# A change to a kernel

A Trainium2 kernel in Tile. Each change is traced through the code before it is run; then its result is given, and at the end why.

## The inputs

From the reference program:

~~~python
D_MODEL = 1024
BATCH = 1
SEQ = 1024
DEPTH = 1
HEAD_DIM = 64
HEADS_PER_GROUP = 8
DILATED_GROUPS = ((128, 1), (512, 4), (2048, 16))
N_GROUPS = len(DILATED_GROUPS)
N_ATTN_HEADS = N_GROUPS * HEADS_PER_GROUP
ATTN_W = N_ATTN_HEADS * HEAD_DIM
ATTN_OUT_W = HEADS_PER_GROUP * HEAD_DIM
BLOCK = 128
REL_BUCKETS = 32
REL_MAX_DISTANCE = 2048
CONV_CHANNELS = D_MODEL
CONV_WIDTH = 31
FFN_HIDDEN = -(-8 * D_MODEL // (3 * 256)) * 256
IN_W = 3 * ATTN_W + 2 * CONV_CHANNELS + 2 * D_MODEL
RMS_EPS = 1e-6
LN_EPS = 1e-5
NEG_INF = -1e30
kernel_name = "hybrid_dilated_attn_conformer_conv_gated_block"
_drawn_inputs = setup_inputs
def setup_inputs(seed: int = 0) -> dict:
    key = jax.random.key(seed)
    ks = jax.random.split(key, 20)
    f32 = jnp.float32
    def nrm(k, shape, scale):
        return jax.random.normal(k, shape, f32) * scale
    def gain(k, shape):
        return 1.0 + 0.05 * jax.random.normal(k, shape, f32)
    return {
        "x": jax.random.normal(ks[0], (BATCH, SEQ, D_MODEL), f32),
        "rel_bias_table": nrm(ks[1], (REL_BUCKETS, N_ATTN_HEADS), 0.2),
        "g_pre_mix": gain(ks[2], (DEPTH, D_MODEL)),
        "w_in": nrm(ks[3], (DEPTH, D_MODEL, IN_W), D_MODEL ** -0.5),
        "b_glu": nrm(ks[4], (DEPTH, 2 * CONV_CHANNELS), 0.02),
        "w_dw": nrm(ks[5], (DEPTH, CONV_WIDTH, CONV_CHANNELS), CONV_WIDTH ** -0.5),
        "b_dw": nrm(ks[6], (DEPTH, CONV_CHANNELS), 0.02),
        "g_conv_ln": gain(ks[7], (DEPTH, CONV_CHANNELS)),
        "b_conv_ln": nrm(ks[8], (DEPTH, CONV_CHANNELS), 0.02),
        "w_conv_out": nrm(ks[9], (DEPTH, CONV_CHANNELS, D_MODEL), CONV_CHANNELS ** -0.5),
        "b_conv_out": nrm(ks[10], (DEPTH, D_MODEL), 0.02),
        "w_attn_out": nrm(ks[11], (DEPTH, ATTN_OUT_W, D_MODEL), ATTN_OUT_W ** -0.5),
        "w_mix_out": nrm(ks[12], (DEPTH, D_MODEL, D_MODEL), D_MODEL ** -0.5),
        "g_post_mix": gain(ks[13], (DEPTH, D_MODEL)),
        "g_pre_ffn": gain(ks[14], (DEPTH, D_MODEL)),
        "w_ffn_in": nrm(ks[15], (DEPTH, D_MODEL, 2 * FFN_HIDDEN), D_MODEL ** -0.5),
        "w_ffn_out": nrm(ks[16], (DEPTH, FFN_HIDDEN, D_MODEL), FFN_HIDDEN ** -0.5),
        "g_post_ffn": gain(ks[17], (DEPTH, D_MODEL)),
    }
def setup_inputs(seed=0):
    import zlib
    import numpy as np
    out = dict(_drawn_inputs(seed))
    spreads = {}
    factors = {'b_glu': 3.046, 'b_conv_ln': 3.637}
    for name, (base, spread) in spreads.items():
        noise = np.random.default_rng([zlib.crc32(name.encode()), seed]).standard_normal(out[name].shape)
        drawn = base * np.exp(spread * noise) if base else spread * noise
        out[name] = __import__('jax').numpy.asarray(drawn.astype(out[name].dtype))
    for name, factor in factors.items():
        out[name] = (out[name] * factor).astype(out[name].dtype)
    return out
~~~

## The kernel

This version passes the check below. Parts that the changes do not touch are left out, as marked.

~~~python
from contextlib import ExitStack
from collections import deque
import math
import concourse.bass as bass
import concourse.tile as tile
from concourse import mybir
from concourse._compat import with_exitstack
F32 = mybir.dt.float32
F32R = mybir.dt.float32r
AF = mybir.ActivationFunctionType
OP = mybir.AluOpType
AX = mybir.AxisListType
T = 1024
D = 1024
KT = 8
H = 512
FF = 2816
FT = FF // 128
TAPS = 31
DILS = (1, 4, 8)
SPAN = 128
NEG = -1e30
RMS_EPS = 1e-6
ROOT = 1 / 32
LN_EPS = 1e-5
RV, RU = 0.42, 0.8
LD, PC = 2, (18, 20, 26)
FIRST = 4
LATE = 1
EARLY = 1
PLAIN = 2
LAST = 5
NSLOT = 41
NRING = 3
NHALF = 12
C_PRE, C_BU, C_BG, C_DW, C_BDW = 0, 8, 16, 24, 24 + 8 * TAPS
C_GLN = C_BDW + 8
C_BLN, C_BCO, C_POST, C_PREF, C_POSTF = (C_GLN + 8 * (i + 1) for i in range(5))
NPAR = C_POSTF + 8
def f(ap):
    return ap.bitcast(F32)
class Build:
    def __init__(self, ctx, tc, aps):
        self.tc, self.nc = tc, tc.nc
        self.__dict__.update(aps)
        self.small = ctx.enter_context(tc.tile_pool(name="small", bufs=1))
        self.pool = ctx.enter_context(tc.tile_pool(name="big", bufs=1))
        self.pctx = None
        self.dram = ctx.enter_context(tc.tile_pool(name="dr", bufs=1, space=bass.MemoryType.DRAM))
# ... lines 50 to 55 left out
    def slot(self, dt=F32, shape=None):
        self.uid += 1
        return self.pool.tile(shape or [128, 1024], dt, tag="b", bufs=NSLOT, name=f"b{self.uid}")
    def ring(self):
        self.uid += 1
        return self.pool.tile([128, 1024], F32, tag="d", bufs=NRING, name=f"d{self.uid}")
    def half(self, dt=F32):
        self.uid += 1
        return self.pool.tile([128, 512], dt, tag="c", bufs=NHALF, name=f"c{self.uid}")
    def banks(self, **tags):
        if self.pctx:
            self.pctx.close()
        self.pctx = ExitStack()
        self.uid += 1
        self.psum = self.pctx.enter_context(self.tc.tile_pool(
            name=f"ps{self.uid}", bufs=1, space=bass.MemoryType.PSUM, reuse_waits="tile"))
        self.tags = tags
    def bank(self, tag="g"):
        self.uid += 1
        return self.psum.tile([128, 512], F32, tag=tag, bufs=self.tags[tag], name=f"p{self.uid}")
    def tiny(self, n, tag, bufs):
        self.uid += 1
        return self.small.tile([128, n], F32, tag=tag, bufs=bufs, name=f"{tag}{self.uid}")
    def bg(self, g):
        e = [g, 0]
        self.gens.append(e)
        return e
    ticks, conv_sums = 0, False
    def later(self, n, step):
        self.plan.setdefault(self.ticks + n, []).append(step)
    def tick(self):
        self.ticks += 1
        for step in self.plan.pop(self.ticks, ()):
            step()
        if self.ticks % self.PIECE == 0 and self.pieces:
            self.one_piece()
        for e in list(self.gens):
# ... lines 93 to 100 left out
    def beat(self):
        if self.fine is None:
            return
        self.credit += self.RATE
        while self.credit >= 1 and self.fine is not None:
            self.credit -= 1
            if next(self.fine, self) is self:
                self.fine = None
    T, sums = None, None
    def first_sums(self, e):
        while self.T is None:
            next(e[0])
        self.sums = e
    def finish(self, e):
        if e in self.gens:
            for _ in e[0]:
                pass
            self.gens.remove(e)
    PIECE = 3
    def one_piece(self):
        self.pieces.popleft()[1]()
    def flush(self, i):
        while any(p[0] <= i for p in self.pieces):
            self.one_piece()
    def load_ahead(self, i):
        while self.sent < min(len(self.jobs), i + 1):
            j = self.sent
            src, n, kind = self.jobs[j]
            self.raw[j] = self.ring() if kind == "row1" else self.slot()
            self.nc.sync.dma_start(self.raw[j][:, :n], src)
            self.sent += 1
    def part(self, i, c):
        nc = self.nc
        n = self.jobs[i][1]
        s = slice(c * n // 2, (c + 1) * n // 2)
        if c == 0:
            self.hl[i] = (self.slot(F32R), self.slot(F32R))
        hi, lo = self.hl[i]
        r = self.raw[i]
        nc.scalar.copy(hi[:, s], r[:, s])
        (nc.vector if c == 0 else self.wsplit).tensor_tensor(lo[:, s], r[:, s], f(hi[:, s]), op=OP.subtract)
        if c == 1:
            del self.raw[i]
    def both(self, x):
        hi, lo = self.slot(F32R), self.slot(F32R)
        self.nc.scalar.copy(hi, x)
        self.wsplit.tensor_tensor(lo, x, f(hi), op=OP.subtract)
        return hi, lo
# ... lines 149 to 182 left out
    def queue_split(self, i):
        while self.queued < min(self.sent, i + 1):
            j = self.queued
            if self.jobs[j][2] == "row2":
                for c in range(3):
                    self.pieces.append((j, lambda j=j, c=c: self.quarters(j, c)))
            elif self.jobs[j][2] != "row1":
                for c in range(2):
                    self.pieces.append((j, lambda j=j, c=c: self.part(j, c)))
            self.queued += 1
    ahead = 0
    def weights(self, i):
        J = self.jobs
        def after(j):
            j += 1
            while j + 1 < len(J) and J[j + 1][2] in ("second", "row2"):
                j += 1
            return j
        j = after(i - 1) if i == 0 or J[i][2] not in ("second", "row2") else i
        j = after(j)
        j += self.ahead
# ... lines 204 to 207 left out
    def timed(self, now, then, load, split):
        self.load_ahead(now[-1])
        self.queue_split(now[-1])
        self.flush(now[-1])
        self.plan.setdefault(self.ticks + load, []).append(lambda: self.load_ahead(then[-1]))
        self.plan.setdefault(self.ticks + split, []).append(lambda: self.queue_split(then[-1]))
        return [self.hl.pop(i) for i in now]
    def pair(self, i):
        J = self.jobs
# ... lines 217 to 220 left out
        todo = [(1, lambda: self.quarters(i, 3)), (8, lambda: self.quarters(i, 4)), (10, lambda: self.quarters(i, 5))]
        if n < len(J) and J[n][2] == "row1":
            todo += [(LD, lambda: self.load_ahead(n + 1))]
            todo += [(k, lambda c=c: self.quarters(n + 1, c)) for c, k in enumerate(PC)]
# ... lines 225 to 247 left out
    def prod(self, ps, w, rhs, first, last):
        nc = self.nc
        hi, lo = w
        for kt in range(4):
            a, b = rhs[kt]
            s = slice(kt * 128, (kt + 1) * 128)
            nc.tensor.matmul(ps, hi[:, s], a, start=first and kt == 0, stop=False, skip_group_check=True)
            nc.tensor.matmul(ps, hi[:, s], b, start=False, stop=False, skip_group_check=True)
            nc.tensor.matmul(ps, lo[:, s], a, start=False, stop=kt == 3, skip_group_check=True)
            self.tick()
    def winograd(self, W, T, f11, f12, f21, f22):
        nc = self.nc
        X, Z = self.bank(), self.bank()
# ... lines 261 to 265 left out
        Z = x1 = None
        self.prod(X, W["S2"], T["T2"], False, False)
        nc.scalar.copy(x2, X)
        V = self.bank()
# ... lines 270 to 284 left out
        V = x2 = None
# ... lines 286 to 289 left out
    def quarter_sums(self, B, blocks):
        nc = self.nc
        T = {n: [] for n in ("T1", "T2", "T3", "T4")}
        T["B11"], T["B21"], T["B22"] = blocks
        def keep(name, x):
            x = self.split(x, H)
            T[name].append((x[:, :H], x[:, H:]))
# ... lines 297 to 339 left out
    def consts(self):
        nc = self.nc
        self.ident = self.small.tile([128, 128], F32, name="ident")
        nc.gpsimd.dma_start(self.ident, self.p_ident)
        tab = self.small.tile([33, 24], F32, name="tab")
# ... lines 345 to 347 left out
        self.vx = [self.small.tile([128, 66], F32R, name=f"vx{i}") for i in range(4)]
        for x in self.vx:
            nc.gpsimd.memset(f(x[:, 64:]), 0.0)
        self.mean_col = self.small.tile([128, 1], F32, name="mean_col")
        nc.vector.memset(self.mean_col, 1.0 / D)
        self.eps_rms = self.small.tile([128, 1], F32, name="eps_rms")
        nc.vector.memset(self.eps_rms, RMS_EPS)
        self.eps_ln = self.small.tile([128, 1], F32, name="eps_ln")
# ... lines 356 to 358 left out
    def col(self, c):
        return self.par[:, c:c + 1]
    def bias_lines(self):
        nc = self.nc
        self.rep = []
        def load(g):
            oh = self.slot()
            nc.sync.dma_start(oh[0:33, :384], self.p_onehot[g])
            return oh
        nxt = load(0)
        yield 10
        for g in range(3):
# ... lines 371 to 376 left out
            line = self.dram.tile([8, 384], F32, name=f"line{g}")
            nc.sync.dma_start(line, oh[64:72, :384])
            rep = self.dram.tile([8, 128, 384], F32, name=f"rep{g}")
# ... lines 380 to 384 left out
    def bias_tile(self, g, hp):
        nc = self.nc
        bt = self.half()
        rep = self.rep[g]
        base = rep.offset + 2 * hp * 128 * 384
        nc.sync.dma_start(bt.rearrange("p (h c) -> p h c", h=2),
                          bass.AP(tensor=rep.tensor, offset=base + 127,
                                  ap=[[383, 128], [128 * 384, 2], [1, 256]]))
        return bt
    def start(self, jobs):
# ... lines 395 to 400 left out
        self.gains = self.small.tile([128, 8], F32, name="gains")
# ... lines 402 to 415 left out
        self.par = self.small.tile([128, NPAR], F32, name="par")
        nc.gpsimd.dma_start(self.par, self.p_par)
        banks = [[self.bank() for _ in range(2)] for _ in range(n)]
        W = [(self.slot(F32R), self.slot(F32R)) for _ in range(n)]
        self.hH, self.hL, acc = [], [], None
        def weight_parts(i, kt):
            s = slice(kt * 128, (kt + 2) * 128)
            wh, wl = W[i]
            nc.scalar.copy(wh[:, s], self.raw[jobs[i]][:, s])
            nc.vector.tensor_tensor(wl[:, s], self.raw[jobs[i]][:, s], f(wh[:, s]), op=OP.subtract)
        def square(kt):
            q = self.slot()
            nc.scalar.activation(q, xs[kt], AF.Square)
            if acc is not None:
                nc.vector.tensor_tensor(q, q, acc, op=OP.add)
            return q
        weight_parts(0, 0)
        for kt in range(KT):
# ... lines 434 to 442 left out
            if kt:
                acc = square(kt - 1)
            self.hH.append(hi)
            self.hL.append(lo)
        acc = square(KT - 1)
# ... lines 448 to 453 left out
        for kt in range(KT):
            s = slice(kt * 128, (kt + 1) * 128)
            for i in range(n):
                for a, b in ((W[i][0], self.hH), (W[i][0], self.hL), (W[i][1], self.hH)):
                    for hf in range(2):
                        nc.tensor.matmul(banks[i][hf], a[:, s], b[kt][:, hf * H:(hf + 1) * H],
                                         start=kt == 0 and a is W[i][0] and b is self.hH,
                                         stop=kt == KT - 1 and a is W[i][1])
                self.tick()
            if kt == KT - 3:
# ... lines 464 to 489 left out
    def h_rhs(self, hf):
        s = slice(hf * H, (hf + 1) * H)
        return lambda kt: (self.hH[kt][:, s], self.hL[kt][:, s])
    def gate_out(self, j, sg, hf, ps, raw):
        nc = self.nc
        s = sg[:, hf * H:(hf + 1) * H]
        if raw:
            nc.vector.tensor_tensor(s, ps, self.rs[:, hf * H:(hf + 1) * H], op=OP.mult)
            ps = s
        nc.scalar.activation(s, ps, AF.Sigmoid, bias=self.col(C_BG + j))
    def glu_out(self, j, sg, hf, ps, raw):
        nc = self.nc
        s = sg[:, hf * H:(hf + 1) * H]
        if raw:
            t = self.half()
            nc.vector.tensor_tensor(t, ps, self.rs[:, hf * H:(hf + 1) * H], op=OP.mult)
            ps = t
        nc.vector.scalar_tensor_tensor(s, ps, self.col(C_BU + j), s, op0=OP.add, op1=OP.mult)
    def gate(self, j, job, raw=False):
        w = self.weights(job)
        sg = self.slot()
        for hf in range(2):
            self.gate_out(j, sg, hf, self.unit(w, self.h_rhs(hf), KT), raw)
        return sg
    def glu(self, j, job, sg, raw=False):
        w = self.weights(job)
        for hf in range(2):
            self.glu_out(j, sg, hf, self.unit(w, self.h_rhs(hf), KT), raw)
        return sg
    def lag(self, b, i):
        return self.col(C_DW + b * TAPS + i)
    def conv_consts(self):
        nc = self.nc
        self.nbu = self.small.tile([128, 8], F32, name="nbu")
        nc.vector.tensor_scalar(self.nbu, self.par[:, C_BU:C_BU + 8], -1.0, None, op0=OP.mult)
        w = self.par[:, C_DW:C_DW + 8 * TAPS].rearrange("p (b i) -> p b i", b=8)
        self.pairs = self.small.tile([128, 8, 15], F32, name="pairs")
        nc.vector.tensor_tensor(self.pairs, w[:, :, 0:30:2], w[:, :, 1:31:2], op=OP.add)
        self.bias2 = self.small.tile([128, 8], F32, name="bias2")
        nc.vector.tensor_scalar(self.bias2, self.par[:, C_BDW:C_BDW + 8], 2.0, None, op0=OP.mult)
    def conv(self):
# ... lines 531 to 533 left out
        def fetch(b):
            u = self.slot()
            nc.sync.dma_start(u, self.d_u[b])
            return u
        def phases(u):
            x = u.rearrange("p (m e) -> p e m", e=2)
            s = self.half()
            nc.gpsimd.tensor_tensor(s, x[:, 0], x[:, 1], op=OP.add)
            return x[:, 0], x[:, 1], s
        nxt, src = fetch(0), None
        yield 0
        for b in range(8):
            while self.un <= b:
                yield 0
            if nxt is None:
                nxt = fetch(b)
                yield 12
            src = src or phases(nxt)
            s, nxt, ahead = src[2], None, None
            A = [self.bank("cv") for _ in range(3)]
            for j in range(16):
                if j == 8 and b < 7 and self.un > b + 1:
                    nxt = fetch(b + 1)
                if j == 14 and nxt is not None:
                    ahead = phases(nxt)
                w = (self.lag(b, 2 * j), self.lag(b, 2 * j + 1) if j < 15 else None,
                     self.pairs[:, b, j:j + 1] if j < 15 else self.lag(b, 30))
                for i in range(3):
                    if w[i] is None:
                        continue
                    if j == 0 and i == 1:
                        nc.vector.tensor_scalar(A[i], src[i], w[i], None, op0=OP.mult)
                    elif j == 0:
# ... lines 567 to 580 left out
            A = s = None
            self.later(8, lambda b=b, o=o: nc.sync.dma_start(self.d_conv[b], o))
            if self.csum is None:
                self.csum = o
            else:
# ... lines 586 to 588 left out
    def channel_sum(self):
        if self.to_sum:
            self.nc.gpsimd.tensor_tensor(self.csum, self.csum, self.to_sum.popleft(), op=OP.add)
    @property
    def conv_gap(self):
        self.cg = (self.cg + 1) % len(self.CONV)
        return self.CONV[self.cg]
    cg, CONV = 0, (0, 1, 0, 0, 0, 1)
    def half_out(self, dst, hf, x):
        self.nc.sync.dma_start(dst[:, hf * H:(hf + 1) * H], x)
    HOLD = 5
    def hold(self, step):
        self.later(self.HOLD, step)
# ... lines 602 to 604 left out
        def sigmoid(x):
            nc.scalar.activation(x, x, AF.Sigmoid, bias=self.col(C_BG + j))
        def f11(z, x):
            nc.vector.tensor_tensor(x, z, x, op=OP.add)
            s[0] = x
            return lambda: sigmoid(x)
        def f22(x, v):
            nc.vector.scalar_tensor_tensor(v, x, self.nbu[:, j:j + 1], v, op0=OP.add, op1=OP.add)
            s[1] = v
        def f12(z, x):
            nc.vector.tensor_tensor(x, z, x, op=OP.add)
            def rest():
                sigmoid(x)
                nc.vector.scalar_tensor_tensor(x, s[1], -1.0, x, op0=OP.mult, op1=OP.mult)
                self.half_out(self.d_u[j], 1, x)
                s[1] = None
            return rest
        def f21(x):
            u = self.half()
            nc.scalar.activation(u, x, AF.Identity, scale=-1.0, bias=self.col(C_BU + j))
            nc.vector.tensor_tensor(u, u, s[0], op=OP.mult)
            self.half_out(self.d_u[j], 0, u)
            self.un = j + 1
# ... lines 628 to 630 left out
        def row1(hf):
            def g(z, x):
                nc.vector.tensor_tensor(x, z, x, op=OP.add)
                def rest():
                    nc.scalar.activation(x, x, AF.Sigmoid)
                    self.hold(lambda: self.half_out(dst[0], hf, x))
                return rest
            return g
        def f22(x, v):
            nc.vector.tensor_tensor(v, x, v, op=OP.add)
            def rest():
                nc.scalar.activation(v, v, AF.Sigmoid, scale=-1.0)
                self.hold(lambda: self.half_out(dst[1], 1, v))
            return rest
        def f21(x):
            o = self.half()
            nc.scalar.activation(o, x, AF.Sigmoid, scale=-1.0)
            self.hold(lambda: self.half_out(dst[1], 0, o))
        self.winograd(self.pair(job), self.T, row1(0), row1(1), f21, f22)
    def qk_pair(self, g, hp, job):
# ... lines 651 to 653 left out
        def perm(t):
            return t if dil == 1 else t.rearrange("p (c m) -> p m c", c=dil)
        def nat(t):
            return t if dil == 1 else t.rearrange("p (m c) -> p m c", c=dil)
        def out(dst, part, hf, t):
            d = dst[part * 128:part * 128 + 128]
            if dil == 1:
                self.half_out(d, hf, t)
            else:
                nc.sync.dma_start(d.rearrange("p (c h m) -> p c h m", c=dil, h=2)[:, :, hf],
                                  t.rearrange("p (c m) -> p c m", c=dil))
        def parts(y, hf, dst, scale):
            h = self.half(F32R)
            if scale is None:
                nc.scalar.copy(h, y)
                nc.vector.tensor_tensor(y.bitcast(F32R), y, f(h), op=OP.subtract)
            else:
                nc.scalar.activation(h, y, AF.Copy, scale=scale)
                nc.vector.scalar_tensor_tensor(y.bitcast(F32R), y, scale, f(h), op0=OP.mult, op1=OP.subtract)
            def store():
                out(dst, 0, hf, f(h))
                out(dst, 1, hf, y)
            self.hold(store)
        def row1(hf):
            def g(z, x):
                y = self.half()
                nc.vector.tensor_tensor(perm(y), nat(z), nat(x), op=OP.add)
                return lambda: parts(y, hf, dk, None)
            return g
        def f22(x, v):
            y = self.half()
            nc.vector.tensor_tensor(perm(y), nat(x), nat(v), op=OP.add)
            return lambda: parts(y, 1, dq, 0.125)
        def f21(x):
            h, l = self.half(F32R), self.half(F32R)
            nc.scalar.activation(perm(h), nat(x), AF.Copy, scale=0.125)
            nc.vector.scalar_tensor_tensor(perm(l), nat(x), 0.125, perm(f(h)), op0=OP.mult, op1=OP.subtract)
            def store():
                out(dq, 0, 0, f(h))
                out(dq, 1, 0, f(l))
            self.hold(store)
        self.winograd(self.pair(job), self.T, row1(0), row1(1), f21, f22)
    def stacks(self, g, hp):
        st = self.tiny(96, "stat", 3).rearrange("p (g u e) -> p g u e", g=3, u=8)
        return [g, hp, [[None] * 3, [None] * 3], None, st]
# ... lines 699 to 715 left out
    def double(self, p, hf):
        s, top, low = slice(hf * H, (hf + 1) * H), slice(0, 64), slice(64, 128)
        for k, a, b in p[2]:
            self.nc.gpsimd.tensor_copy(a[low, s], f(a[top, s]))
            self.nc.gpsimd.tensor_copy(b[top, s], f(b[low, s]))
    def other_stats(self, p):
        for i in range(2):
            self.nc.sync.dma_start(p[4][:, i], self.d_st[i, p[1]].rearrange("(p u) e -> p u e", u=8))
    def values(self, g, hp):
        x = self.slot()
        src = self.d_v[g, hp]
        if g == 0:
            self.nc.sync.dma_start(x, src)
        elif g == 1:
            self.nc.sync.dma_start(x.rearrange("p (b f) -> p b f", b=2),
                                   src.rearrange("(b p c) e -> p b (c e)", b=2, c=4))
        else:
            self.nc.sync.dma_start(x, src.rearrange("(p u) e -> p (u e)", u=8))
        return x
    @staticmethod
    def place(g, u):
        return u % 2 * 4 + u // 2 if g == 1 else u
    def value_parts(self, x, i):
        v = self.slot(F32R)
        d = v.rearrange("p (t e c) -> p t e c", t=8, e=2)
        y = x[:, i * H:(i + 1) * H].rearrange("p (t c) -> p t c", t=8)
        self.nc.scalar.copy(d[:, :, 0], y)
        self.nc.gpsimd.tensor_tensor(d[:, :, 1], y, f(d[:, :, 0]), op=OP.subtract)
        w = self.vx[self.vi % 4]
        self.vi += 1
        self.nc.gpsimd.tensor_copy(w[:, :64], f(d[:, 7, 1]))
        return v, w
    def v(self, g, hg, now, then):
        nc = self.nc
        W = self.timed(now, then, 4, 16)
        def out(i, x):
            for e in range(2):
                if g == 0:
                    nc.sync.dma_start(self.d_v[g, 2 * hg + e][:, (i - 2) * 128:(i + 2) * 128], x[:, e * H:(e + 1) * H])
                    continue
                nc.sync.dma_start(self.d_v[g, 2 * hg + e].rearrange("(t p) c -> p t c", p=128)[:, i - 2:i + 2],
                                  x.rearrange("p (t e c) -> p t e c", t=4, e=2)[:, :, e])
            self.vn += i == 6
        for i in range(0, 8, 2):
            ps = self.bank()
            for e in range(2):
                t = slice((i + e) * 128, (i + e + 1) * 128)
                o = ps[:, e * 256:(e + 1) * 256]
                for kt in range(KT):
                    hi, lo = W[kt // 4]
                    s = slice((kt % 4) * 256, (kt % 4 + 1) * 256)
                    a, b = self.hH[kt][:, t], self.hL[kt][:, t]
                    nc.tensor.matmul(o, a, hi[:, s], start=kt == 0, stop=False)
                    self.beat()
                    nc.tensor.matmul(o, a, lo[:, s], start=False, stop=False)
                    self.beat()
                    nc.tensor.matmul(o, b, hi[:, s], start=False, stop=kt == KT - 1)
                    self.beat()
                    if kt % 2:
                        self.tick()
            if i % 4 == 0:
                x = self.ring()
            if g == 0:
                nc.scalar.copy(x.rearrange("p (e t c) -> p t e c", e=2, t=4)[:, i % 4:i % 4 + 2],
                               ps.rearrange("p (t e c) -> p t e c", t=2, e=2))
            else:
                nc.scalar.copy(x[:, (i % 4) * 256:(i % 4) * 256 + H], ps)
            if i % 4:
                self.later(2, lambda i=i, x=x: out(i, x))
                x = None
    LT, LP = 4, 5
    vi = 0
    normed, loaded = False, False
    def attention(self):
        live, s, total = {}, 0, 96
        order = [(g, 2 * hg + i) for hg in range(2) for g in range(3) for i in range(2)]
        nxt, cur, u, x, V = self.stacks(*order.pop(0)), None, 8, None, None
        for i in range(5):
            self.stack_load(nxt, i)
        def there():
            return nxt[1] // 2 * 3 + nxt[0] < self.vn
        while s < total + self.LP:
            if s < total:
                if x is None and nxt and there():
                    x = self.values(*nxt[:2])
                if u == 8:
                    while not self.normed or x is None:
                        if x is None and there():
                            x, wait = self.values(*nxt[:2]), 45
                        elif x is not None and cur is None and not V:
                            wait -= 1
                            if wait < 0:
                                V = [self.value_parts(x, i) for i in range(2)]
                        yield 0
                    if cur is None:
                        self.double(nxt, 0)
                        self.double(nxt, 1)
                    else:
                        V = []
                    cur, u, nxt = nxt, 0, None
                live[s] = a = {}
                self.att_s(a, cur, V, u)
                u += 1
                if u in (3, 4):
                    if len(V) < 2:
                        V.append(self.value_parts(x, u - 3))
                    if u == 4:
                        x = None
                if u == 6 and cur[0] == 2:
                    self.other_stats(cur)
                if u in (6, 7) and nxt:
                    self.double(nxt, u - 6)
                if u == 8:
                    cur[2] = cur[3] = V = None
                if u == 1 and order:
                    nxt = self.stacks(*order.pop(0))
                for i in range(u - 1, u) if s >= 8 else range(2 * u - 2, 2 * u):
                    if i < 5 and nxt:
                        self.stack_load(nxt, i)
            if 0 <= s - 1 < total:
                self.att_e(live[s - 1])
            yield 0
            if 0 <= s - self.LT < total:
                self.att_t(live, s - self.LT)
                yield 0
            if 0 <= s - self.LP < total:
                yield from self.att_p(live, s - self.LP)
            s += 1
    def att_s(self, a, p, V, u):
        nc = self.nc
        g, hp, ops, bt, st = p
        if g == 0:
            blocks = [u - 1, u] if u else [u]
        elif g == 1:
            blocks = [u - 1, u] if u % 2 else [u]
        else:
            blocks = [u]
        n = 128 * len(blocks)
        q, k = slice(u * 128, (u + 1) * 128), slice(blocks[0] * 128, blocks[0] * 128 + n)
        ps = self.bank("s")
        for hh in range(2):
            y, *x = ops[hh]
            for i in range(2):
                nc.tensor.matmul(ps[:, hh * 256:hh * 256 + n], x[i][:, q], y[:, k], start=i == 0, stop=i == 1)
        sp = self.half()
        for hh in range(2):
            nc.vector.tensor_tensor_reduce(sp[:, hh * 256:hh * 256 + n], ps[:, hh * 256:hh * 256 + n],
                                           bt[:, hh * 256 + 256 - n:(hh + 1) * 256], 1.0, 3e38, OP.add, OP.min,
                                           st[:, g, self.place(g, u), hh:hh + 1])
        a.update(g=g, hp=hp, u=u, blocks=blocks, sp=sp, V=V, p=p, n=n)
    def att_e(self, a):
        nc = self.nc
        sp, n, g, u = a["sp"], a["n"], a["g"], a["u"]
        st = a["p"][4][:, g, self.place(g, u)]
        for hh in range(2):
            nc.scalar.activation(sp[:, hh * 256:hh * 256 + n], sp[:, hh * 256:hh * 256 + n], AF.Exp, scale=-1.0,
                                 bias=st[:, hh:hh + 1], accum_out=st[:, 2 + hh:3 + hh])
        if u == 7 and g < 2:
            self.tokens_out(g, self.d_st[g, a["hp"]], a["p"][4][:, g])
    def tokens_out(self, g, dst, src):
        if g == 0:
            d = dst.rearrange("(u p) e -> p u e", p=128)
            self.nc.sync.dma_start(d, src)
        else:
            self.nc.sync.dma_start(dst.rearrange("(b p c) e -> p b (c e)", b=2, c=4),
                                   src.rearrange("p (b c) e -> p b (c e)", b=2))
    def att_t(self, live, k):
        nc = self.nc
        a, b, hh = live[k & ~1], live[k | 1], k & 1
        u = a["u"]
        items = [(a, u), (b, u), (a, u - 1), (b, u + 1)]
        items = [(x, x["blocks"].index(kb)) for x, kb in items if kb in x["blocks"]]
        ps = self.bank("t")
        for j, (x, i) in enumerate(items):
            c = hh * 256 + i * 128
            nc.tensor.transpose(ps[:, j * 128:(j + 1) * 128], x["sp"][:, c:c + 128], self.ident)
        x = None
        if hh:
            a["sp"] = b["sp"] = None
        n = len(items) * 128
        items = None
        hi, lo = self.half(F32R), self.half(F32R)
# ... lines 898 to 900 left out
    def att_p(self, live, k):
# ... lines 902 to 913 left out
        for j, (kb, x, n, q) in enumerate(todo):
# ... lines 915 to 920 left out
            for i, (y, z) in enumerate(((vh, hi), (vl, hi), (vh, lo))):
                nc.tensor.matmul(o, y, z[:, x:x + n], start=i == 0 and j == 0, stop=i == 2 and j == len(todo) - 1,
                                 skip_group_check=True)
            if j < 2:
# ... lines 925 to 930 left out
        O = self.O
# ... lines 932 to 947 left out
    def spread(self, hp, g):
        x, d = self.slot(), self.d_w[hp]
        for e in range(2):
            self.nc.sync.dma_start(x[e * 64:(e + 1) * 64], bass.AP(
                tensor=d.tensor, offset=d.offset + (2 * g + e) * T, ap=[[0, 64], [1, T]]))
        return x
    def merge(self, hp, st):
# ... lines 955 to 973 left out
        yield 6
        while self.hH is not None or hp > self.turn:
            yield 0
        def load(g):
            y = self.slot()
            nc.sync.dma_start(y, self.d_att[g, hp])
            return y
# ... lines 981 to 1003 left out
    turn = 0
    def split(self, src, n):
        nc = self.nc
        s = self.slot(F32R)
        nc.scalar.copy(s[:, :n], src)
        nc.vector.tensor_tensor(s[:, 512:512 + n], src, f(s[:, :n]), op=OP.subtract)
        return s
    def rhs(self, ops):
        return lambda kt: (ops[kt][:, :512], ops[kt][:, 512:])
    def conv_norm(self):
        nc = self.nc
        ones = self.tiny(128, "ones", 1)
        nc.vector.memset(ones, 1.0 / D)
        mean = self.slot()
        A = []
        def load():
            A.append(self.slot())
            nc.sync.dma_start(A[-1], self.d_conv[len(A) - 1])
        for _ in range(4):
            load()
        yield 3
        for hf in range(2):
            s = slice(hf * H, (hf + 1) * H)
            ps = self.bank("s")
            nc.tensor.matmul(ps, ones, self.csum[:, s], start=True, stop=True)
            nc.scalar.copy(mean[:, s], ps)
        self.csum = None
        yield 1
        q = []
        for b in range(10):
            if b < 4:
                load()
            if b < 8:
                nc.vector.tensor_tensor(A[b], A[b], mean, op=OP.subtract)
            if 0 < b < 9:
                q.append(self.slot())
                nc.scalar.activation(q[-1], A[b - 1], AF.Square)
            if b > 2:
                p = q.pop(0)
                nc.vector.tensor_tensor(q[0], q[0], p, op=OP.add)
            p = None
            yield 3
        mean = None
        yield 3
        pb = yield from self.rstd(q[0], T, self.eps_ln, 8)
        rs = self.slot()
        for hf in range(2):
            nc.scalar.copy(rs[:, hf * H:(hf + 1) * H], pb[hf])
        q = None
        for b in range(9):
            if b < 8:
                nc.vector.tensor_tensor(A[b], A[b], rs, op=OP.mult)
            if b:
                a, A[b - 1] = A[b - 1], None
                o = self.slot()
                nc.scalar.activation(o.rearrange("p (m e) -> p e m", e=2), a.rearrange("p (e m) -> p e m", e=2),
                                     AF.Silu, bias=self.col(C_BLN + b - 1), scale=self.col(C_GLN + b - 1))
                nc.sync.dma_start(self.d_act[b - 1], o)
            yield 1
        yield 2
        self.normed = True
    def conv_split(self):
        self.cop = [[], []]
        nc = self.nc
        def load(i):
            hf, b = divmod(i, 8)
            x = self.half()
            nc.sync.dma_start(x, self.d_act[b][:, hf * H:(hf + 1) * H])
            return x
        x = [load(i) for i in range(3)]
        yield 14
        for i in range(16):
            self.cop[i // 8].append(self.split(x.pop(0), H))
            if i < 13:
                x.append(load(i + 3))
            yield 3 if i < 2 else 1
            while i == 2 and self.hH is not None:
                yield 0
    def rstd_rows(self, m, e):
        nc = self.nc
        v = self.tiny(4, "rr", 4)
        a, r, t = v[:, 0:1], v[:, 1:2], v[:, 2:3]
        nc.scalar.activation(t, m, AF.Sqrt, bias=e)
        nc.vector.tensor_tensor(a, m, e, op=OP.add)
        nc.vector.reciprocal(r, t)
        nc.vector.scalar_tensor_tensor(t, r, r, a, op0=OP.mult, op1=OP.mult)
        nc.vector.tensor_scalar(t, t, -0.5, 1.5, op0=OP.mult, op1=OP.add)
        nc.vector.tensor_tensor(r, r, t, op=OP.mult)
        return r
    def residual(self, banks, x, gain, out, gap=0):
        nc = self.nc
        ss = self.tiny(4, "ss", 4)
        for nh in range(2):
            nc.scalar.activation(out[:, nh * H:(nh + 1) * H], banks[nh], AF.Square, scale=ROOT, accum_out=ss[:, nh:nh + 1])
        yield gap
        nc.vector.tensor_scalar(ss[:, 2:3], ss[:, 0:1], RMS_EPS, None, op0=OP.add)
        r = self.rstd_rows(ss[:, 1:2], ss[:, 2:3])
        yield gap
        for nh in range(2):
            s = slice(nh * H, (nh + 1) * H)
            nc.vector.scalar_tensor_tensor(out[:, s], banks[nh], r, gain[:, s], op0=OP.mult, op1=OP.mult)
            yield gap
        for nh in range(2):
            s = slice(nh * H, (nh + 1) * H)
            nc.vector.tensor_tensor(out[:, s], out[:, s], x[nh], op=OP.add)
            yield gap
    def mix_norm(self, tt, banks, x):
        nc = self.nc
        x2 = self.ring()
        yield from self.residual(banks, x, self.g_mix, x2)
        nc.sync.dma_start(self.d_x2[tt], x2)
        yield 1
        hn = self.slot()
        ss = self.tiny(4, "ss", 4)
        nc.scalar.activation(hn, x2, AF.Square, scale=ROOT, accum_out=ss[:, 0:1])
        r = self.rstd_rows(ss[:, 0:1], self.eps_rms)
        nc.scalar.activation(hn, x2, AF.Copy, scale=r)
        self.hn[tt // 4].append(hn)
        if tt % 4 == 3:
            yield 8
            op, y = [], None
            for kt in range(8):
                ps = self.bank("s")
                for i in range(4):
                    nc.tensor.transpose(ps[:, i * 128:(i + 1) * 128], self.hn[tt // 4][i][:, kt * 128:(kt + 1) * 128], self.ident)
                if y is not None:
                    op.append(self.split(y, H))
                if kt % 2 == 0:
                    x = self.slot()
                y = x[:, (kt % 2) * H:(kt % 2 + 1) * H]
                nc.scalar.activation(y, ps, AF.Copy, scale=self.col(C_PREF + kt))
                self.h2f[tt // 4].append(y)
                yield 1
            op.append(self.split(y, H))
            self.h2[tt // 4] = op
            self.hn[tt // 4] = None
    def row_gain(self, src):
        g = self.slot()
        self.nc.sync.dma_start(g, bass.AP(tensor=src.tensor, offset=src.offset, ap=[[0, 128], [1, D]]))
        return g
def build(ctx, tc, aps):
    B = Build(ctx, tc, aps)
    nc = B.nc
    J = B.jobs
    w_in = aps["w_in"]
    def job(src, n=1024, kind=""):
        J.append((src, n, kind))
        return len(J) - 1
    NQ, NK = 0, 12
    NU, NG, NGA, NGC = 24, 32, 40, 48
    def pair(a, b):
        job(w_in[a], kind="row1")
        return job(w_in[b], kind="row2")
# ... lines 1157 to 1170 left out
    B.d_conv = [B.dram.tile([128, 1024], F32, name=f"dconv{b}") for b in range(8)]
    B.d_ga = [B.dram.tile([128, 1024], F32, name=f"dga{b}") for b in range(8)]
    B.d_act = [B.dram.tile([128, 1024], F32, name=f"dact{b}") for b in range(8)]
    B.d_u = [B.dram.tile([128, 1024], F32, name=f"du{b}") for b in range(8)]
    B.d_qk = {(g, hp): [B.dram.tile([256, 1024], F32, name=f"d{n}{g}{hp}") for n in "kq"]
              for g in range(3) for hp in range(4)}
    B.d_gc = [B.dram.tile([128, 1024], F32, name=f"dgc{b}") for b in range(8)]
    B.d_x2 = [B.dram.tile([128, 1024], F32, name=f"dx2{t}") for t in range(8)]
    B.d_q = {n: [B.dram.tile([128, H], F32, name=f"dq{n}_{p}") for p in range(FT // 2)]
             for n in ("A11", "A12", "A22", "S1", "S2", "S3", "S4")}
    B.d_att = {(g, hp): B.dram.tile([128, T], F32, name=f"datt{g}{hp}") for g in range(3) for hp in range(4)}
    B.d_v = {(g, hp): B.dram.tile([T, 128] if g else [128, T], F32, name=f"dv{g}{hp}") for g in range(3) for hp in range(4)}
    B.d_w = [B.dram.tile([6, T], F32, name=f"dw{p}") for p in range(4)]
    B.d_st = {(g, hp): B.dram.tile([T, 4], F32, name=f"dst{g}{hp}") for g in range(2) for hp in range(4)}
    def u_out(j, x):
        nc.sync.dma_start(B.d_u[j], x)
        B.un = j + 1
# ... lines 1188 to 1206 left out
    B.finish(rn)
    B.hH, B.hL = B.new
    xs = [[x[:, hf * H:(hf + 1) * H] for x in B.xs] for hf in range(2)]
    B.new = B.xs = B.rs = None
    h = [[(x[:, hf * H:(hf + 1) * H], y[:, hf * H:(hf + 1) * H]) for x, y in zip(B.hH, B.hL)] for hf in range(2)]
    qs = B.bg(B.quarter_sums(xs, (h[0][:4], h[0][4:], h[1][4:])))
    h = xs = None
# ... lines 1214 to 1218 left out
    def plain_gate(n, job, early):
        w = B.weights(job)
        for hf in range(2):
# ... lines 1222 to 1226 left out
            else:
                s = B.slot() if hf == 0 else s
                nc.scalar.copy(s[:, hf * H:(hf + 1) * H], ps)
        if not early:
            nc.sync.dma_start(B.d_gc[n], s)
    for n in range(EARLY):
        plain_gate(8 - EARLY + n, early[n], True)
    B.first_sums(qs)
    def beside():
        B.wsplit = nc.gpsimd
        B.conv_sums = True
        B.bg(conv)
# ... lines 1239 to 1253 left out
    for _ in conv:
        pass
    B.gens = [e for e in B.gens if e[0] is not conv]
    B.conv_sums = False
    while B.to_sum:
        B.channel_sum()
    assert bl not in B.gens
    B.banks(g=2, s=2, t=2, o=2)
    B.bank("s")
# ... lines 1263 to 1266 left out
    for i, (g, hg) in enumerate(vj):
# ... lines 1268 to 1271 left out
        elif i == 4:
            assert cn not in B.gens
            cs = B.bg(B.conv_split())
            B.later(20, lambda: B.load_ahead(co[0]))
    B.RATE = RU
    B.PIECE = 3
    for n in range(LATE):
        plain_gate(8 - LATE - EARLY + n, late[n], False)
    B.hH = B.hL = None
    while len(B.cop[0]) < 8:
        next(cs[0])
    mg = {}
    def gate_load(d):
        c = B.slot()
        nc.sync.dma_start(c, d)
        return c
    nxt = gate_load(B.d_gc[0])
    ws = {}
    for n, hf in [(0, 0), (1, 0), (0, 1), (1, 1)] + [(n, hf) for n in range(2, 8) for hf in range(2)]:
        if hf == 0:
            ws[n] = B.weights(co[n])
            mg[n] = nxt
            nxt = gate_load(B.d_gc[n + 1]) if n < 7 else (gate_load(B.d_ga[0]), gate_load(B.d_gc[0]))
        while hf == 1 and len(B.cop[1]) < 8:
            next(cs[0])
        if B.tags["g"] == 2 and B.fine is None:
            B.banks(g=6, s=2)
        ps = B.unit(ws[n], B.rhs(B.cop[hf]), KT)
# ... lines 1300 to 1308 left out
    B.cop = None
    assert B.fine is None
    for e in B.merges:
        B.finish(e)
# ... lines 1313 to 1335 left out
    W = [B.weights(mx[0])]
# ... lines 1337 to 1339 left out
    def load_x(tt):
        x = (B.half(), B.half())
        for nh in range(2):
            nc.sync.dma_start(x[nh], aps["x"][tt * 128:(tt + 1) * 128, nh * H:(nh + 1) * H])
        return x
    B.PIECE = 2
    xt = {0: load_x(0), 1: load_x(1)}
    for tiles in ((0, 1), (2,), (3,), (4,), (5,), (6,), (7,)):
        banks = {tt: (B.bank(), B.bank()) for tt in tiles}
        for kt in range(KT):
# ... lines 1350 to 1352 left out
            for tt in tiles:
                m = mop[tt // 4]
                o = (tt % 4) * 128
                for st, wt, a, b in ((m[kt][:, o:o + 128], W[kt][0], 1, 0), (m[kt][:, o:o + 128], W[kt][1], 0, 0),
                                     (m[kt][:, H + o:H + o + 128], W[kt][0], 0, 1)):
                    for nh in range(2):
                        nc.tensor.matmul(banks[tt][nh], st, wt[:, nh * H:(nh + 1) * H], start=bool(kt == 0 and a),
                                         stop=bool(kt == KT - 1 and b))
                B.tick()
                B.tick()
# ... lines 1363 to 1378 left out
    held = {}
    def spill(p, name, x):
        nc.sync.dma_start(B.d_q[name][p], x)
    def sums(p, a11, a12, a21, a22):
        sub = nc.vector.tensor_tensor
        if a12 is None and a22 is None:
            s3 = B.half()
            sub(s3, a11, a21, op=OP.subtract)
            spill(p, "A11", a11)
            spill(p, "S3", s3)
        elif a12 is None:
            spill(p, "A22", a22)
            sub(a21, a21, a22, op=OP.add)
# ... lines 1392 to 1399 left out
    def ffn_half(j, hf, W):
        o = B.half()
        ps = B.unit(W[0], B.rhs(B.h2[hf]), KT)
        nc.scalar.activation(o, ps, AF.Silu)
        ps = B.unit(W[1], B.rhs(B.h2[hf]), KT)
        nc.vector.tensor_tensor(o, ps, o, op=OP.mult)
        held[j, hf] = o
# ... lines 1407 to 1423 left out
        def plain_sums(n, p=j // 2, q=[held.pop((j + e, hf)) for e in range(2) for hf in range(2)]):
            if n == 0:
                sums(p, q[0], None, q[1], None)
            elif n == 1:
                sums(p, q[0], None, q[1], q[3])
                q[1] = q[3] = None
            else:
                sums(p, q[0], q[2], None, None)
                q.clear()
        for n in range(3):
            B.later(6 + 5 * n + j, lambda n=n, f=plain_sums: f(n))
    NP = FT // 2
    ORDER = (("A11", "B11"), ("A12", "B21"), ("S2", "T2"), ("S1", "T1"), ("S4", "B22"), ("S3", "T3"), ("A22", "T4"))
    wo = aps["w_fo"]
    Wo, al, ws, T2, T3 = {}, {}, {}, {}, {}
    L, R = slice(0, H), slice(H, T)
    def w_load(p, r, c):
        if (p, r) not in Wo:
            Wo[p, r] = B.slot()
        s = (L, R)[c]
        nc.sync.dma_start(Wo[p, r][:, s], wo[2 * p + r][:, s])
    def a_load(k):
        if k < 7 * NP:
            x = B.half()
            nc.sync.dma_start(x, B.d_q[ORDER[k // NP][0]][k % NP])
            al[k] = x
    extra = [(p, 0, 1) for p in range(NP)] + [(p, 1, 1) for p in range(NP)]
    def loads(k):
        a_load(k)
        if k < 2 * NP:
            w_load(k % NP, k // NP, 0)
        while extra and (22 - len(extra)) * 30 <= 22 * (k - LEAD + 1):
            w_load(*extra.pop(0))
    def t2(p):
        if p // 2 not in T2:
            T2[p // 2] = B.slot()
        return T2[p // 2][:, (L, R)[p % 2]]
    def splits(k):
# ... lines 1462 to 1481 left out
        elif name == "T3":
            del T3[p]
        elif name == "T4" and p % 2:
            T2[p // 2] = None
    LEAD, AHEAD = 5, 3
    def first():
        yield 14
        for k in range(AHEAD):
            splits(k)
            yield 3
# ... lines 1492 to 1494 left out
        def f11(z, x):
            nc.vector.tensor_tensor(x, z, x, op=OP.add)
            s[0] = x
            return lambda: nc.scalar.activation(x, x, AF.Silu)
        def f22(x, v):
            nc.vector.tensor_tensor(v, x, v, op=OP.add)
            s[1] = v
        def f12(z, x):
            nc.vector.tensor_tensor(x, z, x, op=OP.add)
            def rest():
                nc.scalar.activation(x, x, AF.Silu)
                nc.vector.scalar_tensor_tensor(x, s[1], -1.0, x, op0=OP.mult, op1=OP.mult)
                if odd:
                    sums(p, held[0], None, held[1], x)
                else:
                    held[1] = x
            return rest
        def f21(x):
            nc.vector.scalar_tensor_tensor(s[0], x, -1.0, s[0], op0=OP.mult, op1=OP.mult)
            if odd:
                sums(p, held[0], s[0], held[1], None)
                held.clear()
            else:
                held[0] = s[0]
                sums(p, held[0], None, held[1], None)
# ... lines 1520 to 1530 left out
    C = [[B.slot() for _ in range(4)], []]
    SS = [[B.tiny(4, "so", 8) for _ in range(4)] for _ in range(2)]
    def square(h, t, c, src):
        q = B.half()
        nc.scalar.activation(q, src, AF.Square, scale=ROOT, accum_out=SS[h][t][:, c:c + 1])
# ... lines 1536 to 1551 left out
    def x2_load(i):
        X2[i] = B.slot()
        nc.sync.dma_start(X2[i], B.d_x2[i])
    def snap(dst, banks):
        for t in range(4):
            nc.scalar.copy(dst[t], banks[t])
    def left0():
        for t in range(4):
            o = C[0][t][:, L]
            nc.vector.tensor_tensor(o, Y[t], o, op=OP.add)
            square(0, t, 0, o)
            yield 1
            nc.vector.tensor_scalar(SS[0][t][:, 2:3], SS[0][t][:, 0:1], RMS_EPS, None, op0=OP.add)
            nc.vector.tensor_tensor(o, o, gain[:, L], op=OP.mult)
            yield 2
    def right1():
        for t in range(4):
            c = C[1][t][:, R]
            square(1, t, 1, c)
            nc.vector.tensor_tensor(c, c, gain[:, R], op=OP.mult)
            nc.vector.tensor_scalar(SS[1][t][:, 2:3], SS[1][t][:, 1:2], RMS_EPS, None, op0=OP.add)
            yield 2
    def half0():
        for t in range(4):
            c = C[0][t][:, R]
            nc.vector.tensor_tensor(c, Y[t], c, op=OP.add)
            yield 1
            yield from out_norm(0, t, (1, c), 1)
    X, Y = [B.bank("x") for _ in range(4)], None
    for i in range(7):
        if i == 1 or i == 3:
            Y = [B.bank("y") for _ in range(4)]
        acc = Y if i in (1, 3, 4) else X
        outer = i == 6
        def mm(t, k, first, last):
            a, w = al[k], ws[k]
            h, l = a[:, t * 128:(t + 1) * 128], a[:, H + t * 128:H + (t + 1) * 128]
            for x, y, e in ((h, w[:, L], 0), (h, w[:, R], 1), (l, w[:, L], 2)):
                nc.tensor.matmul(acc[t], x, y, start=first and e == 0, stop=last and e == 2, skip_group_check=True)
            B.tick()
        n = NP - LAST if i == 6 else NP
        for p in range(n):
            k = i * NP + p
            loads(k + LEAD)
            for t in range(4):
                mm(t, k, p == 0 and i in (0, 1, 3), p == NP - 1)
                if t == 0:
                    splits(k + AHEAD)
# ... lines 1600 to 1627 left out
    ws.clear()
    while any(e in B.gens for e in bg):
        B.tick()
    B.pctx.close()
    assert not B.gens, B.gens
    assert B.sent == len(J) and not B.pieces and not B.hl
def rel_bucket(d):
    import numpy as np
    d = np.maximum(d, 0)
    df = np.maximum(d, 1).astype(np.float32)
    large = 16 + (np.log(df / np.float32(16)) / np.float32(math.log(128)) * np.float32(16)).astype(np.int32)
    return np.where(d < 16, d, np.minimum(large, 31))
def kernel(**inputs):
# ... lines 1641 to 1644 left out
    A = np.ascontiguousarray
    def tiles(w, k):
        n = w.shape[1] // 128
        return A(w.reshape(k, 128, n, 128).transpose(2, 1, 0, 3).reshape(n, 128, k * 128))
# ... lines 1649 to 1651 left out
    def pc(v):
        return v.reshape(-1, 128).T
# ... lines 1654 to 1686 left out
    aps = {n: nc.dram_tensor(n, a.shape, mybir.dt.from_np(a.dtype), kind="ExternalInput").ap()
           for n, a in arrays.items()}
    aps["out"] = nc.dram_tensor("out", (1024, 1024), F32, kind="ExternalOutput").ap()
# ... lines 1690 to 1694 left out
~~~

## The check

Each version is built for the chip and then run in the instruction-level simulator with its race detector on. The run must end, and the outputs must be finite and agree with the reference within bounds. A version can fail by a data race, a semaphore race, a deadlock, NaN or inf, wrong values, a read of memory that it has not written, or a refusal by the build. The simulator fills memory that was never written with NaN and refuses most reads of bytes that still belong to an earlier tile. Tile gives a tile its slot at its first write; tiles of one tag take their slots in the order in which the code first writes them, while other ready work may be reordered; a deadlock over slots is found when the kernel is built.

## Change 1, to the kernel above

~~~diff
--- before.py
+++ after.py
@@ -816,10 +816,10 @@
                 live[s] = a = {}
                 self.att_s(a, cur, V, u)
                 u += 1
-                if u in (3, 4):
+                if u in (4, 5):
                     if len(V) < 2:
-                        V.append(self.value_parts(x, u - 3))
-                    if u == 4:
+                        V.append(self.value_parts(x, u - 4))
+                    if u == 5:
                         x = None
                 if u == 6 and cur[0] == 2:
                     self.other_stats(cur)
@@ -1076,8 +1076,8 @@
             self.cop[i // 8].append(self.split(x.pop(0), H))
             if i < 13:
                 x.append(load(i + 3))
-            yield 3 if i < 2 else 1
-            while i == 2 and self.hH is not None:
+            yield 3 if i < 5 else 1
+            while i == 5 and self.hH is not None:
                 yield 0
     def rstd_rows(self, m, e):
         nc = self.nc
~~~

### Trace

1. Hunks.
 - `attention`: the two `value_parts` calls move from u = 3, 4 to u = 4, 5 (u after its increment), with index `u - 4`, and `x = None` moves to u == 5. Touched: tag "b" slots for `v` and `x`, and the four `vx` tiles.
 - `conv_split`: `yield 3 if i < 5`, and the wait on `self.hH` moves from i == 2 to i == 5. Touched: tag "b" slots in `cop`, tag "c" halves in `x`, and reads of `d_act`.

2. Do both V entries exist before use? Let a pair start at step s0. `att_s` at s0 stores the list object `V=V`. The new appends come at s0+3 (u = 4, index 0) and s0+4 (u = 5, index 1). `LP = 5` puts the first `att_p` of that pair in iteration s0+5. Its body is partly left out, but it cannot run before s0+5, and `V` has two entries by then. The append mutates the same list that the `live` entries hold. Closed by `if 0 <= s - self.LP < total`.

3. Is the first pair different? `V` may be built in the idle loop as `[self.value_parts(x, i) for i in range(2)]`. Then `len(V) < 2` is false at u = 4 and 5, and only `x = None` moves. Neither hunk changes `wait` or `normed`, so the path into `len(V)` keeps its condition.

4. Can a `vx` tile be overwritten early? `self.vx[self.vi % 4]` advances twice per pair, so pair n reuses the tiles of pair n-2. The last `att_p` of pair n-2 is at s0-9+5 = s0-4, before the new write at s0+3. The copy fills columns 0..63, and columns 64, 65 keep their memset. Tracked dependencies order the rest.

5. Does `x` still arrive in time? It drops at u == 5, and the next iteration reaches `if x is None and nxt and there()` with u = 5. The pair ends at u == 8, where the inner loop would also fetch it. Old V is used through s0+4 (`att_p` of s0-1), so both V pairs still overlap in s0+4. The next `x`, formerly loaded at s0+4, now comes at s0+5, saving one slot in that step. During u = 4, however, x stays where it was free before.

6. `conv_split` values: loads i = 0..2 precede the loop and each turn pops one and loads i+3. For i = 0 that loads 3, for i = 5 it loads 8 (hf 1, b 0), and for i = 12 it loads 15. i = 13..15 load nothing. `i // 8` still fills `cop[0]` then `cop[1]`. At the pause three halves are outstanding, as before. `normed` and `assert cn not in B.gens` place the `d_act` stores earlier, so no value changes.

7. How many slots are held across the pause? `split` allocates one "b" slot per call and `cop` keeps it until `B.cop = None`. Formerly i = 0, 1, 2 gave 3 slots; now i = 0..5 gives 6. Splits start after `yield 14` and come four ticks apart, so the sixth is about 20 ticks after the first. One `v` makes 4·2·4 = 32 ticks, so all six exist while `v` or the late gate still reads `hH`.

8. Does `NSLOT = 41` cover that? Printed holders during the last `v`: `hH` and `hL` 16; `W`, two jobs of hi and lo, 4; the late gate's hi and lo, 2; the raw tile for `load_ahead(co[0])`, 1; that is 23. Attention: `ops` holds three operands for each of two heads, 6 for `cur` and, after u = 5, 6 for `nxt`; V gives 2 and x gives 1, so 15. The sum is 38. With the old 3 in `cop` it is 41, exactly the pool. With 6 it is 44. The tile kind and count in `stack_load` and the exact spawn point of the generator are left out, so this is an estimate, but it lands on the limit for the passing code.

9. Can the excess simply stall? A slot frees only after the tile's last reader. The `cop` readers are the `co` units, written after `B.hH = B.hL = None`. `hH` is read until the last `plain_gate`. `nxt` stacks are read by later `att_s`. If a first write needs a 42nd slot while all holders have readers later in code order that have to wait behind it, none of those slots comes free. That is a cycle. The one slot saved in step 5 is smaller than the three added.

10. Are the operands legal? The moved Pool ops in `value_parts` read SBUF only, and the Trainium skill's PSUM page bars GpSimd from PSUM only. `split` takes `src` from an SBUF half here. No bank changes hands.

11. Weighing: values, initialisation and ordering close. The remaining fault is slot exhaustion on tag "b" from three more long-lived `cop` tiles beside `hH`. The forecast is a slot deadlock found at build. The uncertainty lies in the left-out allocation lines.

Verdict before the run: it deadlocks (chance of passing: 36 in 100).

### Result

The version deadlocked.

~~~text
DeadlockException: Deadlock detected!
Tile b1341_8614 (needed by I-8615, InstTensorCopy from kernel.py::742) is waiting for a slot of tag 'b' of pool 'big' (bufs=41); all of that tag's slots are held by b100_806, b1237_8081, b1238_8082, b1239_8085, b1249_8128, b1250_8129, b1256_8174, b1257_8175, b1262_8200, b1263_8204, b1267_8226, b1273_8269, b1274_8273, b1281_8314, b1286_8332, b1290_8360, b1302_8435, b1314_8489, b1315_8490, b1321_8530, b1322_8531, b1326_8546, b1328_8552, b1331_8565, b1332_8566, b1335_8578, b69_614, b71_625, b72_634, b73_645, b76_658, b79_673, b80_686, b87_709, b88_718, b89_731, b91_743, b92_755, b93_764, b98_784, [cut]
If the tiles on a line above must be live at the same time, raise bufs= for their tag or give some of them another tag.
  line 1690, in kernel: with tile.TileContext(nc) as tc:
~~~

## Trying a fix

Steps 7 to 9 found this fault: b1341_8614, the `v` whose copy at line 742 needs a slot, meets all 41 of tag "b" held, in a list that is cut. The wait moved to `i == 5` added three `cop` tiles. A repair must remove them while `hH` lives.

~~~diff
--- before.py
+++ after.py
@@ -1078,5 +1078,5 @@
                 x.append(load(i + 3))
             yield 3 if i < 5 else 1
-            while i == 5 and self.hH is not None:
+            while i == 2 and self.hH is not None:
                 yield 0
     def rstd_rows(self, m, e):
~~~

Pausing at `i == 2` leaves three splits in `cop` instead of six while `hH` and `hL` hold 16 slots, which is the count of the passing code. The later `value_parts` calls and the wider `yield 3` stay. Their risk is small: the second `v` now follows one more `stack_load`, with the old `x` still held, but in the usual case the next `x` is loaded one step later. A tight slot count is the only doubt. Chance of passing: 87 in 100.

The patched version passed the check.

The run confirms that three `cop` tiles across the pause fit with the `value_parts` shift kept; it was not run on a chip. The patch cures the fault and gives up the three extra splits made beside `hH`; the kept `yield 3` likely changes little, since `next(cs[0])` then forces `cop[0]` full. "A repair must remove them" is too strong: no try shows that all three have to go. The slot count behind the try rests on left-out lines, `stack_load` among them; only the run settles that it fits. No other printed line needs mending.

## Why change 1 failed

A slot of tag `b` comes back only after its tile's last reader, and slots are granted in the order of the first writes in the code. A tile kept for readers written later therefore counts against a first write before them when those readers have to wait behind that write. The check's rules give the order of the grants, and the deadlock message shows every slot of the tag held. Before the change the wait at i == 2 protected these lines: `cop` took three slots until the readers of `hH` and `hL` were written.

On a chip. The build stops while the instructions are being ordered, so no program exists and nothing reaches a chip.

The trace in hindsight. The forecast was right. Steps 7 and 9 decided it.

The shift also saves a slot where step 5 does not look: the first new `v` comes at s0+3 instead of s0+2, so s0+2 holds one tile fewer.

Step 8's "exactly the pool" is not proven by the runs. Its sum counts "V gives 2", though step 5 lets old and new V overlap, and it takes all six operands of `nxt` as loaded. It called itself an estimate, and step 9's cycle was inferred. The message settles the exhausted tag and pool, and the patched version shows that the wait's move was needed for the failure. No run tested the moved wait without the `value_parts` shift.

To carry over. When a background generator's pause is moved later, count the long-lived tiles it allocates before the pause, and check that the pool still has a slot for every first write of that tag that the code places before their last readers.
